# A change to a kernel

A Trainium2 kernel in Tile. Each change is traced through the code before it is run; then its result is given, and at the end why.

## The inputs

From the reference program:

~~~python
D_MODEL = 1024
BATCH = 1
SEQ = 512
DEPTH = 2
DEC_BATCH = 8
DEC_SEQ = 4
PAST_LEN = 4096
PAGE_SIZE = 128
D_PLE = 256
EPS = 1e-6
A_GROUPS = 4
D_A = D_MODEL // 2
A_CH = D_A // A_GROUPS
CHUNK = 128
D_B = D_MODEL // 2
CONV_W = 3
C_GROUPS = 4
D_C = D_MODEL // 2
C_CH = D_C // C_GROUPS
POOL_WINDOWS = (2, 4, 8, 16)
MAX_WIN = 16
N_BRANCH = 3
SPLITS = (D_A, 2 * D_A, 2 * D_A + D_B, 2 * D_A + 2 * D_B, 2 * D_A + 3 * D_B, 2 * D_A + 3 * D_B + D_C)
D_IN_TOTAL = 2 * D_A + 3 * D_B + D_C + N_BRANCH * D_MODEL
D_FF = 2816
kernel_name = 'hybrid_chunkmlp_conv_pool_decoder_step'
_drawn_inputs = setup_inputs
def setup_inputs(seed: int = 0) -> dict:
    key = jax.random.key(seed)
    ks = iter(jax.random.split(key, 48))
    def nrm(shape, scale):
        return jax.random.normal(next(ks), shape, jnp.float32) * scale
    def gain(shape):
        return 1.0 + nrm(shape, 0.05)
    L = DEPTH
    return {
        'x_prompt': nrm((BATCH, SEQ, D_MODEL), 1.0),
        'x_sample': nrm((DEC_BATCH, DEC_SEQ, D_MODEL), 1.0),
        'state_conv': nrm((L, DEC_BATCH, CONV_W - 1, D_B), 1.0),
        'state_pool': nrm((L, DEC_BATCH, MAX_WIN - 1, D_C), 1.0),
        'p_prompt': nrm((L, BATCH, SEQ, D_PLE), 1.0),
        'p_sample': nrm((L, DEC_BATCH, DEC_SEQ, D_PLE), 1.0),
        'g_ffn1': gain((L, D_MODEL)),
        'w_ffn1_up': nrm((L, D_MODEL, 2 * D_FF), D_MODEL ** -0.5),
        'w_ffn1_down': nrm((L, D_FF, D_MODEL), D_FF ** -0.5),
        'g_mix': gain((L, D_MODEL)),
        'w_in': nrm((L, D_MODEL, D_IN_TOTAL), D_MODEL ** -0.5),
        'a_ln_g': gain((L, D_A)),
        'a_ln_b': nrm((L, D_A), 0.02),
        'a_ws': nrm((L, A_GROUPS, CHUNK, CHUNK), 0.5 * CHUNK ** -0.5),
        'a_bs': 1.0 + nrm((L, A_GROUPS, CHUNK), 0.1),
        'a_out': nrm((L, D_A, D_MODEL), D_A ** -0.5),
        'b_conv': nrm((L, CONV_W, D_B), CONV_W ** -0.5),
        'b_out': nrm((L, D_B, D_MODEL), D_B ** -0.5),
        'c_w': nrm((L, C_GROUPS, C_CH, C_CH), C_CH ** -0.5),
        'c_scale': 1.0 + nrm((L, D_C), 0.1),
        'c_out': nrm((L, D_C, D_MODEL), D_C ** -0.5),
        'w_o': nrm((L, D_MODEL, D_MODEL), D_MODEL ** -0.5),
        'g_ffn2': gain((L, D_MODEL)),
        'w_ffn2_up': nrm((L, D_MODEL, 2 * D_FF), D_MODEL ** -0.5),
        'w_ffn2_down': nrm((L, D_FF, D_MODEL), D_FF ** -0.5),
        'g_ple': gain((L, D_MODEL)),
        'w_ple_gate': nrm((L, D_MODEL, D_MODEL), D_MODEL ** -0.5),
        'w_ple_proj': nrm((L, D_PLE, D_MODEL), D_PLE ** -0.5),
        'g_final': gain((D_MODEL,)),
    }
def setup_inputs(seed=0):
    import zlib
    import numpy as np
    out = dict(_drawn_inputs(seed))
    spreads = {}
    factors = {'a_ln_b': 2.895, 'g_ffn2': 2.754, 'g_ple': 20.954}
    for name, (base, spread) in spreads.items():
        noise = np.random.default_rng([zlib.crc32(name.encode()), seed]).standard_normal(out[name].shape)
        drawn = base * np.exp(spread * noise) if base else spread * noise
        out[name] = __import__('jax').numpy.asarray(drawn.astype(out[name].dtype))
    for name, factor in factors.items():
        out[name] = (out[name] * factor).astype(out[name].dtype)
    return out
~~~

## The kernel

This version passes the check below.

~~~python
from collections import deque
import numpy as np
import concourse.bass as bass
import concourse.tile as tile
from concourse import mybir
F32 = mybir.dt.float32
F32R = mybir.dt.float32r
AF = mybir.ActivationFunctionType
ALU = mybir.AluOpType
PSUM = bass.MemoryType.PSUM
P = 128
L = 2
D = 1024
KD = D // P
SEQ = 512
NS = 8
TS = 4
T = SEQ + NS * TS
HT = T // 2
DFF = 2816
NFF = DFF // P
FF_PARTS = (4, 6, 6, 6)
NPLE = 2
G = 4
EPS = 1e-6
WINS = (2, 4, 8, 16)
LB = 15
CB = 2
PCOLS = LB + SEQ
QCOLS = NS * (LB + TS)
CCOLS = CB + SEQ
UC = 512
UT = UC // P
NSLOT = 85
LOADS = 5
USE_MERGE = 51
AHEAD = 5
MAX_AHEAD = 24
EXTRA = 0, 2, 0, 2, 0, 2, 2
N_PLAIN = 4
FF_BG = 3
RMS_AT = 6, 13
RMS_AT0 = 16, 2
TOK0 = T - P
GN_FFN1, GN_MIX, GN_FFN2, GN_PLE = range(4)
PB_GF = L * 4 * KD
PB_CS = PB_GF + KD
PB_CW = PB_CS + L * G
PB_IC = PB_CW + L * 3 * G
PB_N = PB_IC + LB
SI_C = G * NS * CB
SI_N = SI_C + G * NS * LB
SO_CP = 0
SO_CS = SO_CP + G * CB
SO_CN = SO_CS + G * NS * CB
SO_PP = 0
SO_PS = SO_PP + G * LB
SO_PN = SO_PS + G * NS * LB
Z_U, Z_V, Z_B, Z_C, Z_XB, Z_XC, Z_G = 0, 4, 8, 12, 16, 20, 24
PRODUCTS = (("W21", "B11"), ("R3", "T2"), ("W22", "B21"), ("R1", "T1"), ("R2", "T3"), ("R4", "B22"), ("W12", "T4"))
N_WEIGHTS = L * (2 * (D * 2 * DFF + DFF * D) + D * 48 * P + 3 * SEQ * D + G * P * P + 2 * D * D + NPLE * P * D)
def _places(seq):
    places = []
    off = 0
    for i, (kind, spec) in enumerate(seq):
        if kind == "P" or spec[0] == 0:
            u0 = i
            at, off = off, off + P * UC * (1 if kind == "P" else 4)
        places.append((at, u0))
    assert off == N_WEIGHTS
    return places
class Null:
    def __getattr__(self, name):
        return self
    def __call__(self, *a, **k):
        return self
    def __getitem__(self, i):
        return self
NULL = Null()
class Kern:
    def __init__(self, nc, ins, outs, sb, pp, plan=None):
        self.nc, self.ins, self.outs = nc, ins, outs
        self.sb = sb
        self.dry = plan is None
        self.seq, self.use = ([], [0]) if self.dry else plan
        self.used = 0
        self.held = ()
        self.extra = 0
        self.names = 0
        self.free = deque(range(NSLOT))
        self.owner = {}
        self.x = [self.mk([P, T], f"x{i}") for i in range(KD)]
        self.ps = [pp.tile([P, 2, 512], F32, tag=f"ps{i}", name=f"ps{i}") for i in range(4)]
        self.psi = 0
        self.rstd = self.mk([P, T], "rstd")
        self.acc = self.mk([P, T], "acc")
        self.cols = self.mk([P, 40], "cols")
        self.ident = self.mk([P, P], "ident")
        self.ones = self.mk([P, P], "ones")
        self.par = self.mk([P, PB_N], "par")
        self.wst = self.mk([P, G, P], "wst")
        self.wsd = self.mk([P, G, NS * TS], "wsd")
        self.mv = self.mk([P, 5, 8], "mv")
        self.cst = self.mk([P, NS * (CB + TS)], "cst")
        self.cso = self.mk([P, SO_CN], "cso")
        self.u = -1
        self.cur = None
        self.left = 0
        self.n_st = [0, 0, 0, 0]
        self.raw = {}
        self.ops = {}
        self.start = True
        self.later = []
        self.bg = deque()
        self.bg_ticks = 1
        self.bg_credit = 0
        if not self.dry:
            self.places = _places(self.seq)
    def mk(self, shape, name, dt=F32):
        return self.sb.tile(shape, dt, tag=name, name=name)
    def slot(self, dt=F32, shape=(P, T)):
        self.used += 1
        if self.dry:
            self.use[-1] = max(self.use[-1], self.used)
            return NULL, 0
        return self.alloc(dt, shape)
    def alloc(self, dt, shape=(P, T)):
        i = self.free.popleft()
        self.names += 1
        return self.sb.tile(list(shape), dt, tag=f"s{i}", name=f"s{i}_{self.names}"), i
    def drop(self, *slots):
        self.used -= len(slots)
        if not self.dry:
            self.release(slots)
    def release(self, slots):
        self.free.extend(s[1] for s in slots)
    def bank(self, n=2):
        t = [self.ps[(self.psi + i) % 4] for i in range(n)]
        self.psi += n
        return t
    def tick(self):
        due = [f for n, f in self.later if n <= 1]
        self.later = [(n - 1, f) for n, f in self.later if n > 1]
        for f in due:
            f()
        self.bg_credit += len(self.bg) / self.bg_ticks
        self.bg_ticks = max(1, self.bg_ticks - 1)
        while self.bg and self.bg_credit > 0:
            self.bg_credit -= 1
            self.bg.popleft()()
    def background(self, fs, ticks):
        self.bg.extend(fs)
        self.bg_ticks = ticks
        self.bg_credit = 0
    def flush(self):
        while self.bg or self.later:
            while self.bg:
                self.bg.popleft()()
            self.tick()
    def weight(self, u):
        kind, spec = self.seq[u]
        return (PRODUCTS[spec[0]][0] if kind == "S" else ""), *self.places[u]
    def new_raw(self, w, u0, readers):
        t = self.alloc(F32)
        self.raw[w, u0] = [t, readers]
        return t[0][:, :UC]
    def read_raw(self, w, u0):
        return self.raw[w, u0][0][0][:, :UC]
    def done_raw(self, w, u0):
        r = self.raw[w, u0]
        r[1] -= 1
        if r[1] == 0:
            self.release((r[0],))
            del self.raw[w, u0]
    def load(self, u):
        w, at, u0 = self.weight(u)
        dma = self.nc.sync.dma_start
        def src(i=0, n=1):
            return self.ins["wts"][at:at + P * UC * n].rearrange("(p c) -> p c", c=UC * n)[:, i * UC:(i + 1) * UC]
        if w == "":
            dma(out=self.new_raw(w, u0, 1), in_=src())
        elif w in ("W12", "W21", "W22"):
            t = self.new_raw(w, u0, 1 if w == "W12" else 2)
            dma(out=t, in_=src(("W11", "W12", "W21", "W22").index(w), 4))
        if w in ("R3", "R2"):
            w = "R1" if w == "R3" else w
            t = self.new_raw(w, u0, 2 if w == "R1" else 1)
            dma(out=t, in_=src(0, 4))
            self.nc.gpsimd.dma_start(out=t, in_=src(1 if w == "R1" else 2, 4), accum_op=ALU.add)
    def split_add(self, u):
        w, _, u0 = self.weight(u)
        if w in ("R3", "R4"):
            a, b = ("R1", "W21") if w == "R3" else ("R3", "W22")
            self.nc.vector.tensor_add(self.new_raw(w, u0, 2 if w == "R3" else 1), self.read_raw(a, u0), self.read_raw(b, u0))
            self.done_raw(a, u0)
            self.done_raw(b, u0)
    def split_hi(self, u):
        w, _, u0 = self.weight(u)
        self.ops[u] = a, b = self.alloc(F32R), self.alloc(F32R)
        self.nc.scalar.activation(a[0][:, :UC], self.read_raw(w, u0), AF.Copy)
    def split_lo(self, u):
        w, _, u0 = self.weight(u)
        hi, lo = (t[0][:, :UC] for t in self.ops[u])
        self.nc.vector.tensor_sub(lo, self.read_raw(w, u0), hi.bitcast(F32))
        self.done_raw(w, u0)
    def stage(self, i):
        u = self.n_st[i]
        if i and self.n_st[i - 1] <= u:
            self.stage(i - 1)
        (self.load, self.split_add, self.split_hi, self.split_lo)[i](u)
        self.n_st[i] += 1
    def unit(self, entry):
        self.u += 1
        if self.dry:
            self.seq.append(entry)
            self.use.append(self.used)
            return NULL, NULL
        self.release(self.held)
        to = self.u + AHEAD
        for v in range(self.n_st[3], self.n_st[3] + self.extra):
            if to < v <= self.u + MAX_AHEAD and self.fits(v + 1):
                to = v
        for i, d in ((3, 0), (2, 1), (1, 2), (0, 2 + LOADS)):
            while self.n_st[i] <= min(to + d, len(self.seq) - 1):
                self.stage(i)
        self.held = self.ops.pop(self.u)
        return tuple(t[0][:, :UC] for t in self.held)
    def fits(self, v):
        return all(self.use[t + 1] + 2 * (v - t + 1) + LOADS + 4 <= NSLOT for t in range(self.u, min(v + 1, len(self.seq))))
    def take(self, name, l, k, m, n=1):
        if self.left == 0:
            entry = ["P", []] if self.dry else self.seq[self.u + 1]
            self.cur = self.unit(entry)
            self.tick()
            self.left = UT
        assert n <= self.left
        o = UT - self.left
        self.left -= n
        if self.dry:
            self.seq[-1][1].extend((name, l, k, m + i) for i in range(n))
        hi, lo = self.cur
        return hi[:, o * P:(o + n) * P], lo[:, o * P:(o + n) * P]
    def mm3(self, ps, w, xs, first, last):
        wh, wl = w
        xh, xl = xs
        for i, (a, b) in enumerate(((wl, xh), (wh, xh), (wh, xl))):
            for h in range(2):
                bh = b[h] if isinstance(b, tuple) else b[:, h * HT:(h + 1) * HT]
                self.nc.tensor.matmul(ps[:, h, :HT], a, bh,
                                      start=first and i == 0, stop=last and i == 2)
    def gemm(self, outs, kouter=False, hooks=()):
        pst = self.bank(len(outs))
        hooks = dict(hooks)
        n = 0
        if kouter:
            order = [(k, i) for k in range(len(outs[0][3])) for i in range(len(outs))]
        else:
            order = [(k, i) for i, o in enumerate(outs) for k in range(len(o[3]))]
        for k, i in order:
            name, l, m, xs, k0 = outs[i]
            self.mm3(pst[i], self.take(name, l, k0 + k, m), xs[k], k == 0, k == len(xs) - 1)
            n += 1
            if n in hooks:
                hooks[n]()
        return pst
    def mm_s(self, ps, w, xs, q, first, last):
        wh, wl = (a[:, q * P:(q + 1) * P] for a in w)
        xh, xl = xs
        for i, (a, b) in enumerate(((wl, xh), (wh, xh), (wh, xl))):
            self.nc.tensor.matmul(ps, a, b, start=first and i == 0, stop=last and i == 2)
    def s_unit(self, i, name, l, m1, m2):
        assert self.left == 0
        return self.unit(("S", (i, name, l, m1, m2)))
    @staticmethod
    def pv(ps):
        return ps[:, :, :HT]
    @staticmethod
    def v2(ap):
        return ap.rearrange("p (h c) -> p h c", h=2)
    def split_to(self, src, hi, lo, scale=None):
        nc = self.nc
        if scale is None:
            nc.scalar.activation(hi, src, AF.Copy)
            nc.vector.tensor_sub(lo, src, hi.bitcast(F32))
        else:
            nc.scalar.activation(hi, src, AF.Copy, scale=scale)
            nc.vector.scalar_tensor_tensor(lo, src, scale, hi.bitcast(F32), op0=ALU.mult, op1=ALU.subtract)
    def rpair(self):
        return self.slot(F32R), self.slot(F32R)
    def split_new(self, src, scale=None):
        a, b = self.rpair()
        hi, lo = a[0][:, :], b[0][:, :]
        self.split_to(src, hi, lo, scale)
        return (hi, lo), (a, b)
    def gain(self, l, which, m):
        o = (l * 4 + which) * KD + m
        return self.par[:, o:o + 1]
    def sumsq(self, m):
        nc = self.nc
        if m == 0:
            nc.scalar.activation(self.acc[:, :], self.x[m][:, :], AF.Square)
        else:
            s = self.slot()
            nc.scalar.activation(s[0][:, :], self.x[m][:, :], AF.Square)
            nc.vector.tensor_add(self.acc[:, :], self.acc[:, :], s[0][:, :])
            self.drop(s)
    def next_in(self, nxt, ms, gain):
        if gain is not None:
            for i in ms:
                ap, sl = self.split_new(self.x[i][:, :], gain(i))
                nxt[0].append(ap)
                nxt[1].extend(sl)
        for i in ms:
            self.sumsq(i)
    def s_inputs(self, gain, full=False):
        nc = self.nc
        h1, h2 = slice(0, HT), slice(HT, T)
        sets, tiles, sl, zs = [], [], [], []
        def steps(q):
            st = {}
            sets.append({})
            def load():
                st["e"] = [self.slot() for _ in range(2)]
                for i in range(2):
                    m = 2 * q + i
                    nc.vector.scalar_tensor_tensor(st["e"][i][0][:, :], self.x[m][:, :], gain(m), self.rstd[:, :],
                                                   op0=ALU.mult, op1=ALU.mult)
            def own(hi, lo=None):
                sl.extend((hi, lo) if lo else (hi,))
                return hi[0], (lo or hi)[0]
            def hi_b():
                E1, E2 = (e[0] for e in st["e"])
                a, b = own(*self.rpair()), own(*self.rpair())
                if full:
                    st["b"] = [(E1[:, :], a[0][:, :], a[1][:, :])]
                    tiles.append((a[0][:, :], a[1][:, :]))
                else:
                    z = self.slot(F32R)
                    zs.append(z)
                    z = z[0]
                    st["b"] = [(E1[:, h1], a[0][:, h1], a[1][:, h1]), (E1[:, h2], z[:, h1], z[:, h2])]
                    tiles.append(((a[0][:, h1], z[:, h1]), (a[1][:, h1], z[:, h2])))
                st["b"].append((E2[:, :], b[0][:, :], b[1][:, :]))
                tiles.append((b[0][:, :], b[1][:, :]))
                for src, hi, lo in st["b"]:
                    nc.scalar.activation(hi, src, AF.Copy)
                st["a"] = a
                for n, t, h in (("B11", a, h1), ("B21", b, h1), ("B22", b, h2)):
                    sets[q][n] = (t[0][:, h], t[1][:, h])
            def lo_b():
                for src, hi, lo in st["b"]:
                    nc.vector.tensor_sub(lo, src, hi.bitcast(F32))
            def sums():
                A, E = (e[0] for e in st["e"])
                st["t"] = self.slot()
                B = st["t"][0]
                nc.vector.tensor_sub(A[:, h1], A[:, h1], A[:, h2])
                nc.vector.tensor_sub(B[:, h2], A[:, h2], E[:, h2])
                nc.vector.tensor_add(B[:, h1], E[:, h2], A[:, h1])
                nc.vector.tensor_sub(A[:, h2], E[:, h1], B[:, h1])
                self.drop(st["e"][1])
            def hi_t():
                A, B = st["e"][0][0], st["t"][0]
                c = own(*self.rpair())
                if full:
                    d = own(*self.rpair())
                    t1, t4 = ((d[0][:, h], d[1][:, h]) for h in (h1, h2))
                    st["h"] = ((A[:, :], d[0][:, :], d[1][:, :]), (B[:, :], c[0][:, :], c[1][:, :]))
                else:
                    a, d = st["a"], own(self.slot(F32R))
                    t1, t4 = (a[0][:, h2], a[1][:, h2]), (d[0][:, h1], d[1][:, h2])
                    st["h"] = ((A[:, h1], *t1), (B[:, :], c[0][:, :], c[1][:, :]), (A[:, h2], *t4))
                for src, hi, lo in st["h"]:
                    nc.scalar.activation(hi, src, AF.Copy)
                sets[q].update(T1=t1, T2=(c[0][:, h1], c[1][:, h1]), T3=(c[0][:, h2], c[1][:, h2]), T4=t4)
            def lo_t():
                for src, hi, lo in st["h"]:
                    nc.vector.tensor_sub(lo, src, hi.bitcast(F32))
                self.drop(st["e"][0], st["t"])
            return load, hi_b, lo_b, sums, hi_t, lo_t
        fs = [steps(q) for q in range(KD // 2)]
        n = len(fs)
        def order(lo, hi):
            return [fs[d - i + lo][i] for d in range(n + hi - lo) for i in range(lo, hi) if 0 <= d - i + lo < n]
        return sets, tiles, sl, zs, order(0, 3) + order(3, 6)
    def tok0(self, i):
        return i * P if i < 4 else TOK0
    def inv_sqrt(self, v, s, r, t):
        nc = self.nc
        nc.scalar.activation(s, v, AF.Sqrt)
        nc.vector.reciprocal(r, s)
        nc.vector.tensor_mul(t, r, r)
        nc.vector.tensor_mul(t, t, v)
        nc.vector.tensor_scalar(t, t, -0.5, 1.5, op0=ALU.mult, op1=ALU.add)
        nc.vector.tensor_mul(r, r, t)
    def rms_sum(self, ps):
        nc = self.nc
        for i in range(5):
            t0 = self.tok0(i)
            nc.tensor.matmul(ps[:, i:i + 1], self.acc[:, t0:t0 + P], self.ones[:, 0:1], start=True, stop=True)
        v = self.cols[:, 0:5]
        r = self.cols[:, 16:21]
        nc.vector.tensor_scalar(v, ps[:, 0:5], 1.0 / D, EPS, op0=ALU.mult, op1=ALU.add)
        self.inv_sqrt(v, self.cols[:, 8:13], r, self.cols[:, 24:29])
        self.diag = self.slot()
        dg = self.diag[0]
        for i in range(4):
            nc.vector.tensor_scalar_mul(dg[:, i * P:(i + 1) * P], self.ident[:, :], r[:, i:i + 1])
        nc.vector.tensor_scalar_mul(dg[:, SEQ:], self.ident[:, P - NS * TS:], r[:, 4:5])
    def rms_bc(self, ps, pd):
        nc = self.nc
        for i in range(4):
            nc.tensor.matmul(ps[:, i * P:(i + 1) * P], self.ones[:, :], self.diag[0][:, i * P:(i + 1) * P], start=True, stop=True)
        nc.tensor.matmul(pd, self.ones[:, :], self.diag[0][:, SEQ:], start=True, stop=True)
        nc.scalar.activation(self.rstd[:, :SEQ], ps, AF.Copy)
        nc.scalar.activation(self.rstd[:, SEQ:], pd, AF.Copy)
        self.drop(self.diag)
    def rms_hooks(self, then=None):
        st = {}
        start, self.start = self.start, False
        def first():
            st["ps"], = self.bank(1)
            self.rms_sum(st["ps"][:, 0, :])
            if start:
                self.later.append((RMS_AT0[1], second))
        def second():
            self.rms_bc(st["ps"][:, 0, :], st["ps"][:, 1, :NS * TS])
            if then:
                self.background(*then)
        if start:
            return ((RMS_AT0[0], first),)
        return tuple(zip(RMS_AT, (first, second)))
    def scaled(self, ps):
        t = self.slot()
        self.nc.vector.tensor_mul(self.v2(t[0][:, :]), self.pv(ps), self.v2(self.rstd[:, :]))
        return t
    def ring_bank(self):
        n = self.psi
        self.psi += 1
        return self.ps[n % 4][:, n // 4 % 2, :]
    def s_pair(self, name, l, m1, m2, sets, s1, s2):
        nc = self.nc
        h1, h2 = slice(0, HT), slice(HT, T)
        q_ = self.slot()
        q1, V = q_[0][:, h1], q_[0][:, h2]
        a, b = s1[0], s2[0]
        for i, (w, x) in enumerate(PRODUCTS):
            bk = self.ring_bank()[:, :HT]
            wt = self.s_unit(i, name, l, m1, m2)
            for q, xs in enumerate(sets):
                self.mm_s(bk, wt, xs[x], q, q == 0, q == len(sets) - 1)
            if w == "W21":
                nc.scalar.activation(q1, bk, AF.Copy)
            elif w == "R3":
                nc.vector.tensor_sub(V, bk, q1)
            elif w == "W22":
                nc.vector.tensor_add(b[:, h1], bk, q1)
            elif w == "R1":
                b5 = bk
            elif w == "R2":
                nc.vector.tensor_add(a[:, h1], bk, V)
                nc.vector.tensor_sub(V, V, b5)
                nc.vector.tensor_sub(a[:, h2], a[:, h1], b5)
            elif w == "R4":
                nc.vector.tensor_sub(b[:, h2], bk, V)
            else:
                nc.vector.tensor_add(a[:, h1], a[:, h1], bk)
            self.tick()
        self.drop(q_)
    def ff_group(self, up, l, j, xg, plain, hs, hsl, then=None, scaled=True):
        nc = self.nc
        t_, o_ = self.slot(), self.slot()
        t, o = t_[0], o_[0]
        a, b = self.rpair()
        hi, lo = a[0][:, :], b[0][:, :]
        hs.append((hi, lo))
        hsl.extend((a, b))
        def dz():
            nc.scalar.activation(t[:, :], t[:, :], AF.Silu)
        def d1():
            nc.vector.tensor_mul(o[:, :], o[:, :], t[:, :])
        def d2():
            nc.scalar.activation(hi, o[:, :], AF.Copy)
        def d3():
            nc.vector.tensor_sub(lo, o[:, :], hi.bitcast(F32))
            self.drop(t_, o_)
        if plain:
            start = self.start
            pg, pu = self.gemm([(up, l, j, xg, 0), (up, l, NFF + j, xg, 0)], kouter=plain == 1,
                               hooks=self.rms_hooks(then=then) if plain == 1 else ())
            def e0():
                nc.vector.tensor_mul(self.v2(t[:, :]), self.pv(pg), self.v2(self.rstd[:, :]))
            def ez():
                nc.scalar.activation(self.v2(t[:, :]), self.pv(pg), AF.Silu)
            def e1():
                nc.vector.tensor_mul(self.v2(o[:, :]), self.pv(pu), self.v2(t[:, :]))
            def e2():
                nc.vector.tensor_mul(o[:, :], o[:, :], self.rstd[:, :])
            fin = (e0, dz, e1, e2, d2, d3) if not scaled else (ez, e1, d2, d3)
            if start:
                fin = (None,) * (RMS_AT0[1] - 1) + fin
        else:
            self.s_pair(up, l, NFF + j, j, xg, o_, t_)
            fin = (dz, d1, d2, d3)
        self.later += [(1 + i, f) for i, f in enumerate(fin) if f]
    def ffn(self, l, which, xin, gin, gain, tail=None):
        nc = self.nc
        xg, xs = xin
        up, dn = f"w_ffn{which}_up", f"w_ffn{which}_down"
        nxt = ([], [])
        sets, xr, sl, zs, steps = self.s_inputs(gin)
        then = steps, UT * N_PLAIN - FF_BG
        def down(m, hs, hsl, j0, last=False):
            pst = self.gemm([(dn, l, m, hs, j0), (dn, l, m + 1, hs, j0)], kouter=last and m == 0)
            for i in range(2):
                xm = self.v2(self.x[m + i][:, :])
                nc.vector.scalar_tensor_tensor(xm, self.pv(pst[i]), 0.5, xm, op0=ALU.mult, op1=ALU.add)
            if last:
                self.next_in(nxt, (m, m + 1), gain)
                if m == 0 and tail:
                    tail()
            if m == KD - 2:
                self.drop(*hsl)
        todo = deque()
        j0 = 0
        self.extra = EXTRA[0]
        for n in FF_PARTS:
            hs, hsl = [], []
            items = len(todo)
            for i in range(n):
                j = j0 + i
                if j == N_PLAIN:
                    self.flush()
                if xg is not xr and len(xr) == KD:
                    xg = xr
                    self.drop(*xs)
                if j == N_PLAIN:
                    self.drop(*zs)
                if j < N_PLAIN:
                    self.ff_group(up, l, j, xg, 1 + j, hs, hsl, then, xg is xr)
                else:
                    self.ff_group(up, l, j, sets, 0, hs, hsl)
                while len(todo) > items * (n - 1 - i) // n:
                    down(*todo.popleft())
            todo.extend((m, hs, hsl, j0) for m in range(0, KD, 2))
            j0 += n
        self.flush()
        self.drop(*sl)
        self.extra = EXTRA[1]
        while todo:
            down(*todo.popleft(), last=True)
        return nxt
    def layer_consts(self, l):
        nc = self.nc
        q = nc.gpsimd
        q.dma_start(out=self.wst[:, :, :], in_=self.ins["wst"][l])
        q.dma_start(out=self.wsd[:, :, :], in_=self.ins["wsd"][l])
        q.affine_select(self.wst[:, :, :], self.wst[:, :, :], pattern=[[0, G], [1, P]],
                        compare_op=ALU.is_ge, fill=0.0, base=0, channel_multiplier=-1)
        q.affine_select(self.wsd[:, :, :], self.wsd[:, :, :], pattern=[[0, G], [1, NS * TS]],
                        compare_op=ALU.is_ge, fill=0.0, base=P - NS * TS, channel_multiplier=-1)
        wsd4 = self.wsd[:, :, :].rearrange("p g (n t) -> p g n t", t=TS)
        q.affine_select(wsd4, wsd4, pattern=[[0, G], [-TS, NS], [0, TS]],
                        compare_op=ALU.is_ge, fill=0.0, base=-(P - NS * TS), channel_multiplier=1)
    @staticmethod
    def nt(ap, t):
        return ap.rearrange("p (n t) -> p n t", t=t)
    def to_seq(self, ps, buf, sbuf, lb, scale=True):
        nc = self.nc
        r = self.rstd
        n1 = SEQ - HT
        sv = self.nt(sbuf, lb + TS)
        parts = ((buf[:, lb:lb + HT], ps[:, 0, :HT], r[:, :HT]),
                 (buf[:, lb + HT:lb + SEQ], ps[:, 1, :n1], r[:, HT:SEQ]),
                 (sv[:, :, lb:], self.nt(ps[:, 1, n1:HT], TS), self.nt(r[:, SEQ:], TS)))
        for o, i, f in parts:
            if scale:
                nc.vector.tensor_mul(o, i, f)
            else:
                nc.scalar.activation(o, i, AF.Copy)
        return sv
    def mix(self, l, xin, gin, gain):
        nc = self.nc
        xg, xs = xin
        st_in = self.slot()
        nc.gpsimd.dma_start(out=st_in[0][:, :SI_N], in_=self.ins["st_in"][l])
        sets, xr, sl, _, steps = self.s_inputs(gin, True)
        def W(z):
            return ("w_in", l, z, xg, 0)
        def W2(z):
            return ("w_in", l, z, xr, 0)
        def pair(z1, z2):
            s1, s2 = self.slot(), self.slot()
            self.s_pair("w_in", l, z1, z2, sets, s1, s2)
            return s1, s2
        yb, yb_s, conv = [], [], {}
        def conv_in(j, c_, x_):
            c, x = c_[0], x_[0]
            sv = self.nt(self.cst[:, :], CB + TS)
            nc.vector.memset(x[:, :CB], 0.0)
            nc.vector.tensor_mul(x[:, CB:CCOLS], x[:, CB:CCOLS], c[:, :SEQ])
            nc.vector.tensor_mul(sv[:, :, CB:], sv[:, :, CB:], self.nt(c[:, SEQ:T], TS))
            o = j * NS * CB
            nc.scalar.activation(self.cso[:, SO_CP + j * CB:SO_CP + (j + 1) * CB], x[:, CCOLS - CB:CCOLS], AF.Copy)
            o = SO_CS + j * NS * CB
            nc.scalar.activation(self.nt(self.cso[:, o:o + NS * CB], CB), sv[:, :, TS:], AF.Copy)
            ys = self.nt(c[:, SEQ:T], TS)
            for k in range(3):
                o = PB_CW + (l * 3 + k) * G + j
                wk = self.par[:, o:o + 1]
                if k == 0:
                    nc.scalar.activation(c[:, :SEQ], x[:, 0:SEQ], AF.Copy, scale=wk)
                    nc.scalar.activation(ys, sv[:, :, 0:TS], AF.Copy, scale=wk)
                else:
                    nc.vector.scalar_tensor_tensor(c[:, :SEQ], x[:, k:k + SEQ], wk, c[:, :SEQ], op0=ALU.mult, op1=ALU.add)
                    nc.vector.scalar_tensor_tensor(ys, sv[:, :, k:k + TS], wk, ys, op0=ALU.mult, op1=ALU.add)
            self.drop(x_)
            conv[j] = c_
        def conv_x(j, ps):
            x_ = self.slot()
            sv = self.to_seq(ps, x_[0], self.cst[:, :], CB)
            o = j * NS * CB
            nc.scalar.activation(sv[:, :, :CB], self.nt(st_in[0][:, o:o + NS * CB], CB), AF.Copy)
            return x_
        def gate_b(j, ps):
            b_ = self.slot()
            b = b_[0]
            nc.vector.tensor_mul(self.v2(b[:, :]), self.pv(ps), self.v2(conv[j][0][:, :]))
            ap, sl = self.split_new(b[:, :])
            yb.append(ap)
            yb_s.extend(sl)
            self.drop(b_, conv.pop(j))
        self.extra = EXTRA[2]
        pc, px = self.gemm([W(Z_C), W(Z_XB)], kouter=True, hooks=self.rms_hooks(then=(steps, 24)))
        conv_in(0, self.scaled(pc), conv_x(0, px))
        for j in range(1, G):
            pc1, = self.gemm([W(Z_C + j)])
            c_ = self.scaled(pc1)
            px1, = self.gemm([W(Z_XB + j)])
            conv_in(j, c_, conv_x(j, px1))
        assert len(xr) == KD
        self.drop(*xs)
        def row(name):
            t = self.slot()
            nc.gpsimd.dma_start(out=t[0][:, :SEQ], in_=self.ins[name][l:l + 1, :].partition_broadcast(P))
            return t
        rows = [row("a_ln_g"), row("a_ln_b")]
        vslots = self.bank(3)
        vb = [vslots[i // 2][:, i % 2, :] for i in range(5)]
        self.extra = EXTRA[3]
        for k in range(KD):
            wh, wl = self.take("w_in", l, k, Z_V, 4)
            xh, xl = xr[k]
            for i in range(5):
                t0 = self.tok0(i)
                for q, (a, b) in enumerate(((xh, wl), (xh, wh), (xl, wh))):
                    nc.tensor.matmul(vb[i], a[:, t0:t0 + P], b, start=(k == 0 and q == 0), stop=(k == KD - 1 and q == 2))
        vs = [self.slot() for _ in range(5)]
        vt = [s[0] for s in vs]
        mv = self.mv
        def v_in(i):
            nc.scalar.activation(vt[i][:, :SEQ], vb[i], AF.Gelu_apprx_tanh)
            nc.vector.bn_stats(mv[:, i, 2:8], vt[i][:, :SEQ])
            nc.vector.bn_aggr(mv[:, i, 0:2], mv[:, i, 2:8])
        def v_stat():
            cv = mv[:, :, 2]
            nc.vector.tensor_scalar_add(cv, mv[:, :, 1], EPS)
            self.inv_sqrt(cv, mv[:, :, 3], mv[:, :, 4], mv[:, :, 5])
        def v_norm(i):
            t = vt[i][:, :SEQ]
            nc.vector.tensor_scalar(t, t, mv[:, i, 0:1], mv[:, i, 4:5], op0=ALU.subtract, op1=ALU.mult)
            nc.vector.tensor_mul(t, t, rows[0][0][:, :SEQ])
        def v_bias(i):
            t = vt[i][:, :SEQ]
            nc.vector.tensor_add(t, t, rows[1][0][:, :SEQ])
            if i == 4:
                nc.gpsimd.dma_start(out=self.outs["cv"][l], in_=vt[4][P - NS * TS:, :SEQ])
                self.drop(rows[0], rows[1])
        for i in range(5):
            v_in(i)
        for j in range(G):
            pb, = self.gemm([W2(Z_B + j)])
            gate_b(j, pb)
        macc, merged, merged_s = [], [], []
        def merge(m):
            a, b = self.rpair()
            hi, lo, src = a[0][:, :], b[0][:, :], macc[m][0][:, :]
            merged.append((hi, lo))
            merged_s.extend((a, b))
            def fin():
                nc.vector.tensor_sub(lo, src, hi.bitcast(F32))
                self.drop(macc[m])
            self.later += [(1, lambda: nc.scalar.activation(hi, src, AF.Copy)), (2, fin)]
        def branch(br, ys, wn, mid=None):
            for m in range(0, KD, 2):
                ts = pair(Z_G + br * KD + m, Z_G + br * KD + m + 1)
                for t_ in ts:
                    nc.scalar.activation(t_[0][:, :], t_[0][:, :], AF.Sigmoid)
                if m == 0 and mid:
                    mid()
                for i, t_ in enumerate(ts):
                    t = t_[0]
                    py, = self.gemm([(wn, l, m + i, ys, 0)])
                    nc.vector.tensor_mul(self.v2(t[:, :]), self.pv(py), self.v2(t[:, :]))
                    if len(macc) < KD:
                        macc.append(t_)
                        continue
                    mc = macc[m + i][0]
                    nc.vector.tensor_add(mc[:, :], mc[:, :], t[:, :])
                    self.drop(t_)
                    if br == 0 and self.used < USE_MERGE and len(merged) == m + i:
                        merge(m + i)
        def conv_done():
            nc.gpsimd.dma_start(out=self.outs["co"][l], in_=self.cso[:, :])
        self.flush()
        self.background([v_stat] + [lambda i=i, f=f: f(i) for i in range(5) for f in (v_norm, v_bias)], 30)
        self.extra = EXTRA[4]
        branch(1, yb, "b_out", conv_done)
        self.drop(*yb_s)
        pooled, pooled_s = {}, {}
        st_po = self.slot()
        po = st_po[0]
        def pool_in(j, ps, st):
            st["sl"] = [self.slot() for _ in range(4)]
            buf, sm = st["sl"][0][0], st["sl"][3][0]
            nc.vector.memset(buf[:, :LB], 0.0)
            sv = st["sv"] = self.to_seq(ps, buf, sm[:, :QCOLS], LB, False)
            o = SI_C + j * NS * LB
            nc.scalar.activation(sv[:, :, :LB], self.nt(st_in[0][:, o:o + NS * LB], LB), AF.Copy)
            nc.scalar.activation(po[:, SO_PP + j * LB:SO_PP + (j + 1) * LB], buf[:, PCOLS - LB:PCOLS], AF.Copy)
            o = SO_PS + j * NS * LB
            nc.scalar.activation(self.nt(po[:, o:o + NS * LB], LB), sv[:, :, TS:], AF.Copy)
        def pool_mean(j, st):
            win = WINS[j]
            buf, ta, tb, sm = (t[0] for t in st["sl"])
            cur, scur = buf, sm[:, :QCOLS]
            w = 1
            tmp = [(ta, sm[:, QCOLS:2 * QCOLS]), (tb, sm[:, 2 * QCOLS:3 * QCOLS])]
            while w < win:
                nx, snx = tmp[0]
                tmp.reverse()
                nc.vector.tensor_add(nx[:, 2 * w - 1:PCOLS], cur[:, 2 * w - 1:PCOLS], cur[:, w - 1:PCOLS - w])
                nc.vector.tensor_add(snx[:, 2 * w - 1:QCOLS], scur[:, 2 * w - 1:QCOLS], scur[:, w - 1:QCOLS - w])
                cur, scur = nx, snx
                w *= 2
            out = st["out"] = tmp[0][0]
            cs = self.nt(scur, LB + TS)
            nc.vector.scalar_tensor_tensor(out[:, :SEQ], cur[:, LB:PCOLS], 1.0 / win, buf[:, LB:PCOLS],
                                           op0=ALU.mult, op1=ALU.subtract)
            nc.vector.scalar_tensor_tensor(self.nt(out[:, SEQ:T], TS), cs[:, :, LB:], 1.0 / win,
                                           st["sv"][:, :, LB:], op0=ALU.mult, op1=ALU.subtract)
            h = win - 1
            nc.vector.tensor_mul(out[:, :h], cur[:, LB:LB + h], self.par[:, PB_IC:PB_IC + h])
            nc.vector.tensor_sub(out[:, :h], out[:, :h], buf[:, LB:LB + h])
            st["o"] = next(t for t in st["sl"] if t[0] is out)
            self.drop(*(t for t in st["sl"] if t is not st["o"]))
        def pool_out(j, st):
            ap, ps_ = self.split_new(st["out"][:, :])
            pooled[j] = ap
            pooled_s[j] = ps_
            self.drop(st["o"])
            if len(pooled) == G:
                nc.gpsimd.dma_start(out=self.outs["po"][l], in_=po[:, :SO_PN])
                self.drop(st_po, st_in)
        yc, yc_s = [], []
        def c_mix():
            for j in range(G):
                pc, = self.gemm([("c_w", l, 0, [pooled[j]], j)])
                t_ = self.slot()
                o = PB_CS + l * G + j
                nc.vector.tensor_scalar_mul(self.v2(t_[0][:, :]), self.pv(pc), self.par[:, o:o + 1])
                self.drop(*pooled_s[j])
                ap, sl = self.split_new(t_[0][:, :])
                yc.append(ap)
                yc_s.extend(sl)
                self.drop(t_)
        for j in (3, 2, 1, 0):
            st = {}
            pj, = self.gemm([W2(Z_XC + j)])
            pool_in(j, pj, st)
            self.background([lambda j=j, st=st: pool_mean(j, st), lambda j=j, st=st: pool_out(j, st)], 3)
        self.flush()
        branch(2, yc, "c_out", c_mix)
        self.drop(*yc_s)
        ya, ya_s = [], []
        us = []
        def spatial(g):
            pm, = self.bank(1)
            gc = slice(g * P, (g + 1) * P)
            for n in range(4):
                nc.tensor.matmul(pm[:, 0, n * P:(n + 1) * P], vt[n][:, gc], self.wst[:, g, :], start=True, stop=True)
            s0 = P - NS * TS
            nc.tensor.matmul(pm[:, 1, :NS * TS], vt[4][s0:, gc], self.wsd[s0:, g, :], start=True, stop=True)
            t_ = self.slot()
            t = t_[0]
            bs = rows[0][0][:, gc]
            nc.vector.tensor_add(self.nt(t[:, :SEQ], P), self.nt(pm[:, 0, :], P), bs.unsqueeze(1).to_broadcast([P, 4, P]))
            nc.vector.tensor_add(self.nt(t[:, SEQ:T], TS), self.nt(pm[:, 1, :NS * TS], TS),
                                 bs[:, :TS].unsqueeze(1).to_broadcast([P, NS, TS]))
            nc.vector.tensor_mul(t[:, :], t[:, :], us[g][0][:, :])
            self.drop(us[g])
            ap, sl = self.split_new(t[:, :])
            ya.append(ap)
            ya_s.extend(sl)
            self.drop(t_)
            if g == G - 1:
                self.drop(rows[0], *vs)
                if l + 1 < L:
                    self.layer_consts(l + 1)
        self.flush()
        rows[:] = [row("a_bs")]
        for j in range(G):
            pu, = self.gemm([W2(Z_U + j)])
            t_ = self.slot()
            nc.scalar.activation(self.v2(t_[0][:, :]), self.pv(pu), AF.Gelu_apprx_tanh)
            us.append(t_)
            if j:
                spatial(j - 1)
        branch(0, ya, "a_out", lambda: spatial(G - 1))
        self.drop(*ya_s)
        self.drop(*sl)
        for m in range(len(merged), KD):
            merge(m)
        self.flush()
        nxt = ([], [])
        self.extra = EXTRA[5]
        for m in range(0, KD, 2):
            pst = self.gemm([("w_o", l, m, merged, 0), ("w_o", l, m + 1, merged, 0)], kouter=(m == 0))
            for i in range(2):
                xm = self.x[m + i]
                nc.vector.tensor_add(self.v2(xm[:, :]), self.pv(pst[i]), self.v2(xm[:, :]))
            self.next_in(nxt, (m, m + 1), gain)
        self.drop(*merged_s)
        return nxt
    def ple_inputs(self, l):
        nc = self.nc
        self.pp_in = ([], [])
        for k in range(NPLE):
            t = self.slot()
            nc.gpsimd.dma_start(out=t[0][:, :], in_=self.ins["pT"][l, k])
            ap, sl = self.split_new(t[0][:, :])
            self.pp_in[0].append(ap)
            self.pp_in[1].extend(sl)
            self.drop(t)
    def ple(self, l, xin, gain):
        nc = self.nc
        xg, xs = xin
        pp, pp_s = self.pp_in
        nxt = ([], [])
        def gate(m, ps):
            t_ = self.scaled(ps)
            nc.scalar.activation(t_[0][:, :], t_[0][:, :], AF.Sigmoid)
            return t_
        def proj(m, t_):
            py, = self.gemm([("w_ple_proj", l, m, pp, 0)])
            t = t_[0]
            nc.vector.tensor_mul(self.v2(t[:, :]), self.pv(py), self.v2(t[:, :]))
            nc.vector.tensor_add(self.x[m][:, :], self.x[m][:, :], t[:, :])
            self.drop(t_)
            self.next_in(nxt, (m,), gain)
        def W(m):
            return ("w_ple_gate", l, m, xg, 0)
        self.extra = EXTRA[6]
        p0, p1 = self.gemm([W(0), W(1)], kouter=True, hooks=self.rms_hooks())
        p2, = self.gemm([W(2)])
        self.flush()
        ts = [gate(m, ps) for m, ps in ((0, p0), (1, p1), (2, p2))]
        for m in range(3):
            proj(m, ts[m])
        for m in range(3, KD):
            ps, = self.gemm([W(m)])
            proj(m, gate(m, ps))
        self.drop(*xs)
        self.drop(*pp_s)
        return nxt
    def run(self):
        nc = self.nc
        nc.gpsimd.memset(self.ones[:, :], 1.0)
        nc.gpsimd.affine_select(self.ident[:, :], self.ones[:, :], pattern=[[1, P]], compare_op=ALU.is_equal,
                                fill=0.0, base=0, channel_multiplier=-1)
        def gain(l, which):
            return lambda m: self.gain(l, which, m)
        nc.scalar.dma_start(out=self.par[:, :], in_=self.ins["par"])
        for k in range(KD):
            (nc.scalar if k % 2 else nc.sync).dma_start(out=self.x[k][:, :], in_=self.ins["xT"][k])
            if k % 2 == 0 and not self.dry:
                self.stage(0)
        xg = ([], [])
        for k in range(KD):
            ap, sl = self.split_new(self.x[k][:, :], self.gain(0, GN_FFN1, k))
            xg[0].append(ap)
            xg[1].extend(sl)
            if k < 4 and not self.dry:
                self.stage(3)
            if k:
                self.sumsq(k - 1)
        self.sumsq(KD - 1)
        self.background([lambda: self.layer_consts(0)], 3)
        for l in range(L):
            xg = self.ffn(l, 1, xg, gain(l, GN_FFN1), gain(l, GN_MIX))
            xg = self.mix(l, xg, gain(l, GN_MIX), gain(l, GN_FFN2))
            xg = self.ffn(l, 2, xg, gain(l, GN_FFN2), gain(l, GN_PLE), lambda: self.ple_inputs(l))
            xg = self.ple(l, xg, gain(l + 1, GN_FFN1) if l + 1 < L else None)
        for _, f in self.rms_hooks():
            f()
        self.flush()
        for m in range(KD):
            t = self.slot()
            nc.vector.scalar_tensor_tensor(t[0][:, :], self.x[m][:, :], self.par[:, PB_GF + m:PB_GF + m + 1],
                                           self.rstd[:, :], op0=ALU.mult, op1=ALU.mult)
            (nc.scalar if m % 2 else nc.sync).dma_start(out=self.outs["yT"][m], in_=t[0][:, :])
            self.drop(t)
def _plan():
    k = Kern(NULL, NULL, NULL, NULL, NULL)
    k.run()
    return k.seq, k.use
def _layout(inputs, seq):
    a = {k: np.asarray(v) for k, v in inputs.items()}
    f32 = np.float32
    def block(name, l, k, m):
        if name == "c_w":
            return a[name][l, k + m]
        return a[name][l, k * P:(k + 1) * P, m * P:(m + 1) * P]
    parts = []
    for kind, spec in seq:
        if kind == "P":
            part = [block(*s) for s in spec]
        elif spec[0] == 0:
            _, name, l, m1, m2 = spec
            part = [block(name, l, 2 * q + i, m) for m in (m1, m2) for i in range(2) for q in range(KD // 2)]
        else:
            continue
        parts.append(np.concatenate(part, 1).ravel())
    wts = np.concatenate(parts)
    tok = np.concatenate([a["x_prompt"].reshape(SEQ, D), a["x_sample"].reshape(NS * TS, D)], 0)
    xT = np.ascontiguousarray(tok.T).reshape(KD, P, T)
    p = np.concatenate([a["p_prompt"].reshape(L, SEQ, -1), a["p_sample"].reshape(L, NS * TS, -1)], 1)
    pT = np.ascontiguousarray(p.transpose(0, 2, 1)).reshape(L, NPLE, P, T)
    gn = np.stack([a["g_ffn1"], a["g_mix"], a["g_ffn2"], a["g_ple"]], 1)
    par = np.concatenate([
        gn.reshape(L * 4 * KD, P).T,
        a["g_final"].reshape(KD, P).T,
        a["c_scale"].reshape(L * G, P).T,
        a["b_conv"].reshape(L * 3 * G, P).T,
        np.tile((1.0 / np.arange(1, LB + 1)).astype(f32), (P, 1)),
    ], 1)
    sc = a["state_conv"].reshape(L, NS, CB, G, P).transpose(0, 4, 3, 1, 2).reshape(L, P, -1)
    sp = a["state_pool"].reshape(L, NS, LB, G, P).transpose(0, 4, 3, 1, 2).reshape(L, P, -1)
    ws = a["a_ws"]
    wst = ws.transpose(0, 3, 1, 2)
    wsd = np.tile(ws[:, :, :TS, :TS].transpose(0, 3, 1, 2), (1, P // TS, 1, NS))
    c = np.ascontiguousarray
    return {
        "wts": wts, "xT": xT, "pT": pT, "par": c(par), "st_in": c(np.concatenate([sc, sp], 2)),
        "wst": c(wst), "wsd": c(wsd), "a_ln_g": c(a["a_ln_g"]), "a_ln_b": c(a["a_ln_b"]),
        "a_bs": c(a["a_bs"].reshape(L, -1)),
    }
_IN = {
    "wts": (N_WEIGHTS,), "xT": (KD, P, T), "pT": (L, NPLE, P, T), "par": (P, PB_N), "st_in": (L, P, SI_N),
    "wst": (L, P, G, P), "wsd": (L, P, G, NS * TS), "a_ln_g": (L, SEQ), "a_ln_b": (L, SEQ), "a_bs": (L, SEQ),
}
_OUT = {"yT": (KD, P, T), "co": (L, P, SO_CN), "po": (L, P, SO_PN), "cv": (L, NS * TS, SEQ)}
def kernel(**inputs):
    import concourse.bacc as bacc
    from concourse.bass_utils import run_bass_kernel_spmd
    plan = _plan()
    nc = bacc.Bacc("TRN2", target_bir_lowering=False, num_devices=1)
    ins = {n: nc.dram_tensor(f"in_{n}", s, F32, kind="ExternalInput").ap() for n, s in _IN.items()}
    outs = {n: nc.dram_tensor(f"out_{n}", s, F32, kind="ExternalOutput").ap() for n, s in _OUT.items()}
    with tile.TileContext(nc) as tc:
        with tc.tile_pool(name="sb", bufs=1) as sb, tc.tile_pool(name="pp", bufs=1, space=PSUM) as pp:
            with tc.manual_schedule():
                Kern(nc, ins, outs, sb, pp, plan).run()
    arrays = {f"in_{n}": v for n, v in _layout(inputs, plan[0]).items()}
    r = run_bass_kernel_spmd(nc, [arrays], core_ids=[0]).results[0]
    y = r["out_yT"].reshape(D, T).T
    co, po = r["out_co"], r["out_po"]
    def state(st, o, b, t):
        s = st[:, :, o:o + G * b * t].reshape(L, P, G, b, t)
        return np.ascontiguousarray(s.transpose(0, 3, 4, 2, 1)).reshape(L, b, t, G * P)
    return (
        np.ascontiguousarray(y[:SEQ]).reshape(1, SEQ, D),
        np.ascontiguousarray(y[SEQ:]).reshape(NS, TS, D),
        state(co, SO_CP, 1, CB), state(co, SO_CS, NS, CB), state(po, SO_PP, 1, LB), state(po, SO_PS, NS, LB),
        r["out_cv"].reshape(L, NS, TS, SEQ),
    )
~~~

## The check

Each version is built for the chip and then run in the instruction-level simulator with its race detector on. The run must end, and the outputs must be finite and agree with the reference within bounds. A version can fail by a data race, a semaphore race, a deadlock, NaN or inf, wrong values, a read of memory that it has not written, or a refusal by the build. The simulator fills memory that was never written with NaN and refuses most reads of bytes that still belong to an earlier tile. Tile gives a tile its slot at its first write; tiles of one tag take their slots in the order in which the code first writes them, while other ready work may be reordered; a deadlock over slots is found when the kernel is built.

## Change 1, to the kernel above

~~~diff
--- before.py
+++ after.py
@@ -37,10 +37,10 @@
 AHEAD = 5
 MAX_AHEAD = 24
 EXTRA = 0, 2, 0, 2, 0, 2, 2
-N_PLAIN = 4
+N_PLAIN = 5, 4
 FF_BG = 3
 RMS_AT = 6, 13
-RMS_AT0 = 16, 2
+RMS_AT0 = 7, 1
 TOK0 = T - P
 GN_FFN1, GN_MIX, GN_FFN2, GN_PLE = range(4)
 PB_GF = L * 4 * KD
@@ -428,7 +428,8 @@
             if then:
                 self.background(*then)
         if start:
-            return ((RMS_AT0[0], first),)
+            self.later.append((RMS_AT0[0], first))
+            return ()
         return tuple(zip(RMS_AT, (first, second)))
     def scaled(self, ps):
         t = self.slot()
@@ -498,7 +499,7 @@
                 nc.vector.tensor_mul(o[:, :], o[:, :], self.rstd[:, :])
             fin = (e0, dz, e1, e2, d2, d3) if not scaled else (ez, e1, d2, d3)
             if start:
-                fin = (None,) * (RMS_AT0[1] - 1) + fin
+                fin = (None,) * (sum(RMS_AT0) - 5) + fin
         else:
             self.s_pair(up, l, NFF + j, j, xg, o_, t_)
             fin = (dz, d1, d2, d3)
@@ -509,7 +510,8 @@
         up, dn = f"w_ffn{which}_up", f"w_ffn{which}_down"
         nxt = ([], [])
         sets, xr, sl, zs, steps = self.s_inputs(gin)
-        then = steps, UT * N_PLAIN - FF_BG
+        plain = N_PLAIN[0 if self.start else 1]
+        then = steps, UT * plain - FF_BG - (sum(RMS_AT0) - 4 if self.start else 0)
         def down(m, hs, hsl, j0, last=False):
             pst = self.gemm([(dn, l, m, hs, j0), (dn, l, m + 1, hs, j0)], kouter=last and m == 0)
             for i in range(2):
@@ -529,14 +531,14 @@
             items = len(todo)
             for i in range(n):
                 j = j0 + i
-                if j == N_PLAIN:
+                if j == plain:
                     self.flush()
                 if xg is not xr and len(xr) == KD:
                     xg = xr
                     self.drop(*xs)
-                if j == N_PLAIN:
+                if j == plain:
                     self.drop(*zs)
-                if j < N_PLAIN:
+                if j < plain:
                     self.ff_group(up, l, j, xg, 1 + j, hs, hsl, then, xg is xr)
                 else:
                     self.ff_group(up, l, j, sets, 0, hs, hsl)
@@ -553,8 +555,8 @@
     def layer_consts(self, l):
         nc = self.nc
         q = nc.gpsimd
-        q.dma_start(out=self.wst[:, :, :], in_=self.ins["wst"][l])
-        q.dma_start(out=self.wsd[:, :, :], in_=self.ins["wsd"][l])
+        nc.sync.dma_start(out=self.wst[:, :, :], in_=self.ins["wst"][l])
+        nc.sync.dma_start(out=self.wsd[:, :, :], in_=self.ins["wsd"][l])
         q.affine_select(self.wst[:, :, :], self.wst[:, :, :], pattern=[[0, G], [1, P]],
                         compare_op=ALU.is_ge, fill=0.0, base=0, channel_multiplier=-1)
         q.affine_select(self.wsd[:, :, :], self.wsd[:, :, :], pattern=[[0, G], [1, NS * TS]],
@@ -780,10 +782,18 @@
             pool_in(j, pj, st)
             self.background([lambda j=j, st=st: pool_mean(j, st), lambda j=j, st=st: pool_out(j, st)], 3)
         self.flush()
-        branch(2, yc, "c_out", c_mix)
+        us = []
+        def u_in(j):
+            pu, = self.gemm([W2(Z_U + j)])
+            t_ = self.slot()
+            nc.scalar.activation(self.v2(t_[0][:, :]), self.pv(pu), AF.Gelu_apprx_tanh)
+            us.append(t_)
+        def c_mid():
+            c_mix()
+            u_in(0)
+        branch(2, yc, "c_out", c_mid)
         self.drop(*yc_s)
         ya, ya_s = [], []
-        us = []
         def spatial(g):
             pm, = self.bank(1)
             gc = slice(g * P, (g + 1) * P)
@@ -810,11 +820,8 @@
         self.flush()
         rows[:] = [row("a_bs")]
         for j in range(G):
-            pu, = self.gemm([W2(Z_U + j)])
-            t_ = self.slot()
-            nc.scalar.activation(self.v2(t_[0][:, :]), self.pv(pu), AF.Gelu_apprx_tanh)
-            us.append(t_)
             if j:
+                u_in(j)
                 spatial(j - 1)
         branch(0, ya, "a_out", lambda: spatial(G - 1))
         self.drop(*ya_s)
@@ -865,11 +872,11 @@
         p2, = self.gemm([W(2)])
         self.flush()
         ts = [gate(m, ps) for m, ps in ((0, p0), (1, p1), (2, p2))]
-        for m in range(3):
+        for m in range(KD):
+            if len(ts) < min(m + 2, KD):
+                ps, = self.gemm([W(m + 1)])
+                ts.append(gate(m + 1, ps))
             proj(m, ts[m])
-        for m in range(3, KD):
-            ps, = self.gemm([W(m)])
-            proj(m, gate(m, ps))
         self.drop(*xs)
         self.drop(*pp_s)
         return nxt
@@ -882,19 +889,17 @@
             return lambda m: self.gain(l, which, m)
         nc.scalar.dma_start(out=self.par[:, :], in_=self.ins["par"])
         for k in range(KD):
+            if k in (0, 3, 5, 7) and not self.dry:
+                self.stage(0)
             (nc.scalar if k % 2 else nc.sync).dma_start(out=self.x[k][:, :], in_=self.ins["xT"][k])
-            if k % 2 == 0 and not self.dry:
-                self.stage(0)
         xg = ([], [])
         for k in range(KD):
+            if k % 2 == 0 and not self.dry:
+                self.stage(3)
             ap, sl = self.split_new(self.x[k][:, :], self.gain(0, GN_FFN1, k))
             xg[0].append(ap)
             xg[1].extend(sl)
-            if k < 4 and not self.dry:
-                self.stage(3)
-            if k:
-                self.sumsq(k - 1)
-        self.sumsq(KD - 1)
+        self.later += [(1 + k // 2, lambda k=k: self.sumsq(k)) for k in range(KD)]
         self.background([lambda: self.layer_consts(0)], 3)
         for l in range(L):
             xg = self.ffn(l, 1, xg, gain(l, GN_FFN1), gain(l, GN_MIX))
~~~

### Trace

1. The hunks, in order.
   - Constants: `N_PLAIN` becomes `5, 4` and `RMS_AT0` becomes `7, 1`.
   - `rms_hooks` at start: `first` goes on `self.later` instead of being a gemm hook. It touches one PSUM bank, `acc`, `cols`, the diag slot and `rstd`.
   - `ff_group` at start: padding becomes `sum(RMS_AT0) - 5`.
   - `ffn`: `plain` is 5 for the first call and 4 later; the tick budget in `then` changes.
   - `layer_consts`: two loads move from the gpsimd queue to sync (`wst`, `wsd`).
   - `mix`: `us[0]` is made inside branch 2 through `u_in` and `c_mid`.
   - `ple`: gates run one ahead of projections.
   - `run`: weight stages are moved, and `sumsq` is put on `self.later`.

2. Tick count of the first group. `take` ticks only when `self.left == 0`, and `UT` is 512/128 = 4. Group 0 is `gemm` of two outputs over 8 k-blocks, 16 takes. Ticks 1 to 4 therefore fall in group 0, ticks 5 to 8 in group 1 and ticks 9 to 12 in group 2.

3. `sumsq` timing. Entries `(1 + k // 2, ...)` run at tick 1 (k = 0, 1) through tick 4 (k = 6, 7). Square of k = 0 writes `acc` first and the list keeps order. `rms_sum` reads `acc` at tick 7 or later, so `acc` is complete; this closes.

4. When does `first` run? `hooks=self.rms_hooks(then=then) if plain == 1 else ()` is evaluated before `gemm` starts, so `(7, first)` is queued before tick 1. Its count drops to 1 after tick 6, and it is due at tick 7. That is the third unit of group 1.

5. When does `second` run? `tick` rebuilds the list with `self.later = [(n - 1, f) ...]` before running `f()`. `first` then executes `self.later.append((RMS_AT0[1], second))` with `RMS_AT0[1]` = 1. `second` is appended at the end of the list and is due at tick 8.

6. When does `e0` of group 0 run? After the gemm, past tick 4, `xg is xr` is false, so `fin` is `(e0, dz, e1, e2, d2, d3)`. Padding is 7 + 1 - 5 = 3 Nones, so `e0` is entered with `1 + i` = 4. Tick 5 makes it 3, tick 6 makes it 2 and tick 7 makes it 1, so it is due at tick 8 as well.

7. Which of the two is first inside tick 8? After tick 7 rebuilds the list it reads `[(1, e0), (2, dz), ...]`, and `second` is then appended behind these. `due` keeps list order, so `e0` is emitted before `second`. In the passing version `first` ran in a hook at item 16, before `fin` was appended. `second` with count 2 then stood ahead of `e0` with count 2, so the shared tick was harmless there. The move of `first` onto `later` turned that order round.

8. What does `e0` read? `nc.vector.tensor_mul(self.v2(t[:, :]), self.pv(pg), self.v2(self.rstd[:, :]))`. `rstd` is written only in `rms_bc`, by the two Copy activations at its end, and `rms_bc` is called only from `second`. No earlier instruction writes `rstd`: `mk` only creates the tile, and this is the first ffn of layer 0. Dependency tracking works on program order, so it cannot make `e0` wait for a writer emitted after it. `e0` reads all 544 columns of never-written `rstd`.

9. A second place in the same path: which bank does `first` take? Group 0 takes `ps0, ps1` (psi 0 to 2), and group 1 takes `ps2, ps3` (psi 4). At tick 7 `self.bank(1)` gives `ps[4 % 4]`, which is `ps0`, and `ps0` is `pg` of group 0. `rms_sum` issues `matmul(ps[:, i:i + 1], ..., start=True, stop=True)` on columns 0 to 4 of half 0, before `e0` has evacuated `pg`. Per the Trainium skill's PSUM page, such a `first_mm` matmul overwrites its outputs. Five gate columns are lost, so group 0 would be wrong even with `rstd` available. Previously `first` took `ps2`.

10. `layer_consts` on sync: `wst` is filled by DMA and then trimmed by `affine_select` on GpSimd, a tracked write-then-read-and-write. For the second layer the call follows the last `spatial` matmuls in program order, and the tracked reads of the old values hold the load back. No fault here.

11. `plain` = 5: j = 4 is i = 0 of the second part, still plain, and `flush` and `drop(*zs)` happen at j = 5 only. Budget is 20 - 3 - 4 = 13 ticks from tick 8, against 20 ticks in five groups; the flush covers a remainder.

12. `c_mid`: `c_mix` takes 4 blocks and `u_in(0)` 8, so `left` returns to 0; two 4-block `py` gemms restore it before the next `s_unit` assertion. `us` is defined before use, and `xr` is still held (`sl` drops later).

13. `ple`: at m = 0 and 1 `ts` has 3 entries; at m = 2 gate 3 is made; at m = 6 gate 7; at m = 7 none. Every `ts[m]` exists when used.

14. `run`: four `stage(0)` loads, then `stage(3)` at k = 0, 2, 4, 6 covers units 0 to 3, all loaded. The allocation order differs from before but is consistent.

15. Weighing. Two faults are certain on every schedule. The bank clobber alone would give finite wrong values. The unwritten `rstd` read is caught at the reading instruction, long before outputs are compared. The forecast is a read of memory never written; a builder objection to a tile read before its first write is the main alternative, and how the builder treats it is not printed.

Verdict before the run: it reads memory that it has not written, or goes out of bounds (chance of passing: 4 in 100).

### Result

The version read memory that it had not written, or went out of bounds.

~~~text
RuntimeError: Attempt to read data for sbuf tensor rstd_75 (id: 14) accessed memory that's uninitialized
~~~

## Trying a fix

Steps 7 and 8 found it: `rstd_75` is most likely the tile from `self.mk([P, T], "rstd")`, read by `e0`; 75 and id 14 look like allocation labels, not counts. `RMS_AT0 = 7, 1` set it off. Queuing `second` before `fin` also cures step 9's clobber.

~~~diff
--- before.py
+++ after.py
@@ -41,5 +41,5 @@
 FF_BG = 3
 RMS_AT = 6, 13
-RMS_AT0 = 7, 1
+RMS_AT0 = 4, 2
 TOK0 = T - P
 GN_FFN1, GN_MIX, GN_FFN2, GN_PLE = range(4)
~~~

Tick 4 runs the last two `sumsq` calls, then `first`, which takes `ps2` and queues `second` ahead of `fin`. With one pad, both `second` and `e0` fall on tick 6, in that order; group 1 reaches `ps0` only at tick 7. The background budget becomes 15. Inputs switch at j = 3, where tick 13 emits the last `lo_b` before any matmul of that group. Roughly 54 slots plus weight stages fit 85; a fault hidden in a later hunk remains the risk. Chance of passing: 90 in 100.

The patched version passed the check.

The pass agrees with the order `second`, then `e0`, that the code gives at tick 6; nothing was run on a chip. The patch cures the fault: `e0` now follows the copies that write `rstd`, so it waits for them. It gives up the later ticks 7 and 8 for `first` and `second`, but `first` stays on `later`. The queue order of `second` is not itself what cures step 9's clobber: `first` gets `ps2` because it runs before group 1 calls `bank`. The other hunks were not tested alone.

## Why change 1 failed

Two rules decide: in the code, entries of `later` due at one tick run in list order, and Tile's dependencies follow program order, so no wait on a later writer arises. Before the change, the gemm hook at item 16 ran `first` before `fin` was queued, which put `second` ahead on the shared tick. A chip would multiply by whatever `rstd` held, which is wrong data (not run).

The trace in hindsight. The forecast was right. Steps 4 to 8 decided it, and their numbers hold when recounted. A detail of step 1 is false: `first` does not touch `rstd`; `rms_bc`, called from `second`, writes it, as step 8 says.

Step 9's second fault also holds by the code, but it is incomplete. In the failing version group 2 takes `ps1`, which is group 0's `pu`, and writes it from tick 9, while `e1` is due at tick 10. The patched version has neither clobber: `e0` reads `ps0` at tick 6 and `e1` reads `ps1` at tick 8, ahead of the new writes at ticks 7 and 9. Wrong values from either were not run.

Step 15's open doubt is settled: the build did not object, and the simulated read did.

To carry over. When a producer is moved onto a delayed-callback list, compute the due tick of each producer and reader and, on a tie, their list order. Then recheck which ring bank the moved call takes and whether its old contents have been read.
